# A change to a kernel

A Trainium2 kernel in raw Bass. Each change is traced through the code before it is run; then its result is given, and at the end why.

## The inputs

From the reference program:

~~~python
D_MODEL = 1024
BATCH = 1
SEQ = 512
DEPTH = 2
GRID_W = 64
CTX_LEN = 256
HEAD_DIM = 64
MIX_HALF = D_MODEL // 2
N_MOD = 9
D_FF = ((8 * D_MODEL // 3 + 127) // 128) * 128
EPS = 1e-6
ROPE_THETA = 10000.0
NEG = -1e30
N_EVEN = (DEPTH + 1) // 2
N_ODD = DEPTH // 2
A_HEADS = MIX_HALF // HEAD_DIM
A_KV_HEADS = A_HEADS // 4
WINDOW = 128
A_BLOCK = 128
A_W = A_HEADS * HEAD_DIM
A_KV = A_KV_HEADS * HEAD_DIM
B_GROUPS = MIX_HALF // HEAD_DIM
B_CHUNK = 128
B_W = B_GROUPS * HEAD_DIM
EVEN_SPLIT = [A_W, A_W + A_KV, A_W + 2 * A_KV, A_W + 2 * A_KV + B_W]
EVEN_IN = A_W + 2 * A_KV + 2 * B_W
EVEN_MIX = A_W + B_W
POOL_WINDOWS = (2, 4, 8, 16)
C_GROUPS = len(POOL_WINDOWS)
C_W = MIX_HALF
C_GROUP_W = C_W // C_GROUPS
D_HEADS = MIX_HALF // HEAD_DIM
D_W = D_HEADS * HEAD_DIM
NA_ROWS = 8
NA_COLS = 16
ODD_SPLIT = [C_W, C_W + D_W, C_W + 2 * D_W]
ODD_IN = C_W + 3 * D_W
ODD_MIX = C_W + D_W
DEPTH_2 = 1
HEAD_DIM_2 = 128
DN_HEADS = D_MODEL // 256
CONV_WIDTH = 4
CHUNK = 64
def setup_inputs(seed=0):
    out = dict(first_inputs(seed))
    for name, value in second_inputs(seed + 1).items():
        if name != "x":
            out[name + "_2"] = value
    return out
def setup_inputs(seed=0):
    import zlib
    import numpy as np
    out = dict(_drawn_inputs(seed))
    spreads = {}
    factors = {'ctx': 2.836,
     'a_q_gain': 8.0,
     'a_k_gain': 8.0,
     'a_sink': 8.0,
     'b_v_gain': 7.67,
     'b_bias': 3.44,
     'c_scale': 2.851,
     'd_q_gain': 8.0,
     'd_k_gain': 8.0,
     'd_rpb': 8.0,
     'norm_w_2': 5.685,
     'dn_dt_bias_2': 8.0,
     'dn_norm_w_2': 8.0,
     'q_norm_w_2': 8.0,
     'k_norm_w_2': 8.0}
    for name, (base, spread) in spreads.items():
        noise = np.random.default_rng([zlib.crc32(name.encode()), seed]).standard_normal(out[name].shape)
        drawn = base * np.exp(spread * noise) if base else spread * noise
        out[name] = jnp.asarray(drawn.astype(out[name].dtype))
    for name, factor in factors.items():
        out[name] = (out[name] * factor).astype(out[name].dtype)
    return out
~~~

## The kernel

This version passes the check below. Parts that the changes do not touch are left out, as marked.

~~~python
import concourse.bass as bass
from concourse import mybir
import math
import numpy as np
from contextlib import ExitStack
P = 128
D = 1024
KD = D // P
TX, TC = 512, 256
T = TX + TC
TZ = T + 2
ZROW = T + 64
SHIFT = T
# ... lines 14 to 26 left out
HF = TX - P
# ... lines 28 to 115 left out
def build(nc, t):
# ... lines 117 to 123 left out
    with ctx:
# ... lines 125 to 129 left out
        def sb(name, at, shape, dt=f32):
# ... lines 131 to 172 left out
        rsum = small("rsum", [4])
        esink = small("esink", [4])
        rinv = small("rinv", [4])
# ... lines 176 to 447 left out
        for at in [(PROD[0].n, 0), (PROD[1].n, 0)]:
# ... lines 449 to 624 left out
        def drain_row(dve, stage, n, dst, lead=0):
            dve.wait_ge(tile_done, done(n))
            for g, s, e, a in stage.parts:
                to = TC if g == 0 else 0
                ins = nc.vector.tensor_tensor(dst[:, lead + s:lead + e], acc(n, a, a + e - s),
                                              rf[:, to:to + e - s], ALU.mult)
            if stage.biased:
                link(dve, "dve", ins)
                for g, s, e, a in stage.parts:
                    ins = nc.vector.tensor_scalar(dst[:, lead + s:lead + e], dst[:, lead + s:lead + e],
                                                  acc(n, SHIFT + g, SHIFT + g + 1), None, ALU.add)
            ins.then_inc(drained, 1)
# ... lines 637 to 1039 left out
        def formed_dve(dve, f, up, pairs):
            late = []
            for k, n in enumerate(up.n):
# ... lines 1043 to 1059 left out
                def hidden_lo(k, jj, half):
# ... lines 1061 to 1065 left out
                    ins = nc.vector.tensor_tensor(fhidl[:, k, at], val[:, half, 0:HF], fhidh[:, k, at], ALU.subtract)
                    if not half:
                        ins.then_inc(hid_done, 1)
# ... lines 1069 to 1125 left out
                for part, col in ((slice(0, TC), HF + 1), (slice(TC, HF), HF)):
                    ins = nc.vector.scalar_tensor_tensor(val[:, 0, part], val[:, 0, part], shift[:, col:col + 1],
                                                         gate[:, 0, part], ALU.subtract, ALU.mult)
                ins.then_inc(f_read, 1)
# ... lines 1130 to 1228 left out
        def ffn_dve(dve, f):
            k, layer, s = NORM_OF_FFN[f], f // 2, 2 * (f % 2)
            tok = ffn_parts(f)[0][0].tokens
            for up, down, pairs in ffn_parts(f):
                def hidden(n, j):
                    jj, b = j // 2, j // 2 % 2
                    p, gate = scr[:, 2 + b, 0:tok], scr[:, b, 0:tok]
                    if f == 3 and TILES[n].unnormed:
# ... lines 1237 to 1239 left out
                        ins = nc.vector.tensor_tensor(p if j % 2 else gate, acc(n, TC, T), rf[:, TC:T], ALU.mult)
# ... lines 1241 to 1243 left out
                        link(dve, "dve", ins)
                        dve.wait_ge(silu_done, pairs + jj + 1)
                        ins = nc.vector.scalar_tensor_tensor(p, p, acc(n, SHIFT, SHIFT + 1), gate, ALU.add, ALU.mult)
                    elif f < 3:
# ... lines 1248 to 1251 left out
                        ins = nc.vector.tensor_tensor(to, acc(n, 0, T), rf[:, 0:T], ALU.mult)
# ... lines 1253 to 1255 left out
                        link(dve, "dve", ins)
                        dve.wait_ge(silu_done, pairs + jj + 1)
                        for g, _, _, a in up.parts:
                            part = slice(a, a + (TX, TC)[g])
                            ins = nc.vector.scalar_tensor_tensor(p[:, part], p[:, part],
                                                                 acc(n, SHIFT + g, SHIFT + g + 1), gate[:, part],
                                                                 ALU.add, ALU.mult)
                    else:
# ... lines 1264 to 1267 left out
                        ins = nc.vector.tensor_tensor(p, gate, acc(n, 0, tok), ALU.mult)
                    ins.then_inc(drained, 1)
# ... lines 1270 to 1290 left out
        def link(eng, name, ins):
            chain[name] = chain.get(name, 0) + 1
            ins.then_inc(S(name + "_chain"), 1)
            eng.wait_ge(S(name + "_chain"), chain[name])
# ... lines 1295 to 1339 left out
        def mod_finish(dve, layer, kind, c, both, ins):
            m = mod[:, layer, kind, c, 0:both]
            if kind % 3 == 1:
                link(dve, "dve", ins)
                ins = nc.vector.scalar_tensor_tensor(amul[:, layer, kind // 3, c, 0:both], m, 1.0,
                                                     bc(ngain[:, layer, kind // 3, c], [P, 4, both]),
                                                     ALU.add, ALU.mult)
            elif kind in (2, 8):
                link(dve, "dve", ins)
                ins = nc.vector.tensor_scalar(m, m, 0.5, None, ALU.mult)
            ins.then_inc(mod_done, 1)
# ... lines 1351 to 1538 left out
        def head_reciprocals(dve, gr):
            dve.wait_ge(hn_sd, gr.number + 1)
            nc.vector.reciprocal(gr.rr[:, 0, 0:gr.total], gr.rr[:, 0, 0:gr.total]).then_inc(hn_r, 1)
# ... lines 1542 to 1560 left out
        at_qk, at_s, at_e, at_p, at_t, at_pc, at_pv, at_o = [S("att_" + x) for x in
            ("scores", "scores_read", "exp", "probs", "transposed", "probs_t", "pv", "out")]
        O0, PT0 = 3072, 2048
        class Unit:
# ... lines 1565 to 1568 left out
            def probs(self, c, w):
                return self.s[:, self.i % 2, c:c + w]
# ... lines 1571 to 1581 left out
        def att_pe(pe, name, fill):
            us = units[name]
            for i in range(len(us) + 2):
                if i < len(us):
                    u = us[i]
                    if i >= 1:
                        pe.wait_ge(at_s, u.u)
                    for q, k, c, w in u.keys:
                        last = nc.tensor.matmul(u.scores(c, w), q, k, start=True, stop=True)
                    last.then_inc(at_qk, 1)
                if 1 <= i < len(us) + 1:
                    u = us[i - 1]
                    pe.wait_ge(at_p, u.u + 1)
                    if u.i >= 1:
                        pe.wait_ge(at_pc, u.u)
                    for j in range(len(u.vals)):
                        last = nc.tensor.transpose(psum[:, PT0 + j * P:PT0 + (j + 1) * P],
                                                   u.probs(j * P, P), ident[:])
                    last.then_inc(at_t, 1)
                if i > 1:
                    u = us[i - 2]
                    pe.wait_ge(at_pc, u.u + 1)
                    if u.i >= 1:
                        pe.wait_ge(at_o, u.u)
                    for j, v in enumerate(u.vals):
                        last = nc.tensor.matmul(u.sums(), v, u.pt[:, u.u % 2, j * P:(j + 1) * P],
                                                start=j == 0, stop=j == len(u.vals) - 1)
                    last.then_inc(at_pv, 1)
                fill(att_fills(name)[i])
        def att_act(act, name, fill):
            us = units[name]
            for i in range(len(us) + 2):
                if 1 <= i < len(us) + 1:
                    u = us[i - 1]
                    act.wait_ge(at_t, u.u + 1)
                    if u.i >= 2:
                        act.wait_ge(at_pv, u.u - 1)
                    nc.scalar.activation(u.pt[:, u.u % 2, 0:len(u.vals) * P],
                                         psum[:, PT0:PT0 + len(u.vals) * P], ACT.Copy).then_inc(at_pc, 1)
                if i < len(us):
                    u = us[i]
                    w, k = len(u.vals) * P, u.u % 4
                    act.wait_ge(at_s, u.u + 1)
                    nc.scalar.activation(u.probs(0, w), u.probs(0, w), ACT.Exp, bias=nmx[:, k:k + 1],
                                         accum_out=rsum[:, k:k + 1]).then_inc(at_e, 1)
                fill(att_fills(name)[i])
        def att_dve(dve, name, fill, settle):
            us = units[name]
            def scale_scores(u):
                w, k = len(u.vals) * P, u.u % 4
                dve.wait_ge(at_qk, u.u + 1)
                if u.i > 1:
                    dve.wait_ge(at_t, u.u - 1)
                for c, cw, m, scale in u.segs:
                    ins = nc.vector.scalar_tensor_tensor(u.probs(c, cw), u.scores(c, cw), scale, m,
                                                         ALU.mult, ALU.add)
                link(dve, "dve", ins)
                link(dve, "dve", nc.vector.reduce_max(nmx[:, k:k + 1], u.probs(0, w), AX.X))
                nc.vector.tensor_scalar(nmx[:, k:k + 1], nmx[:, k:k + 1], -1.0, None, ALU.mult).then_inc(at_s, 1)
            def divide(u):
                w, k = len(u.vals) * P, u.u % 4
                dve.wait_ge(at_e, u.u + 1)
                link(dve, "dve", nc.vector.reciprocal(rinv[:, k:k + 1], rsum[:, k:k + 1]))
                nc.vector.tensor_scalar(u.probs(0, w), u.probs(0, w), rinv[:, k:k + 1], None,
                                        ALU.mult).then_inc(at_p, 1)
            for i in range(len(us) + 2):
                settle()
                if i < len(us):
                    scale_scores(us[i])
                fill(att_fills(name)[i])
                if i < len(us):
                    divide(us[i])
                if i > 1:
                    u = us[i - 2]
                    dve.wait_ge(at_pv, u.u + 1)
                    nc.vector.tensor_copy(u.out, u.output()).then_inc(at_o, 1)
        ev_loaded, ev_mask_in = consts, S("masks_loaded")
        EV_IN = 16 * len(const_loads) + 48
        EQ, EU, EO = ST["ev_qkv"], ST["ev_uv"], ST["ev_out"]
        e_sq, e_sum, e_root, e_r, e_spr, e_kn, e_rot, e_part, e_rope = [S("ev_" + x) for x in
            ("sq", "sum", "root", "r", "spread", "k_normed", "rotated", "rot_parts", "roped")]
        e_perm, v_tr, v_cp, v_sq, v_sum, v_gained = [S(x) for x in
# ... lines 1664 to 1674 stand in the diff
            def __init__(self, *stages):
                self.units = [(s, k, q) for s in stages for k in range(s.tiles) for q in range(s.chunks)]
                self.at, self.late = 0, []
            def take(self, count, within=False):
                part = self.units[self.at:self.at + count]
                if within:
                    part = [u for u in part if u[:2] == part[0][:2]]
                self.at += len(part)
                return part
            def left(self):
                return self.at < len(self.units)
            def finished(self):
                late, self.late = self.late, []
                return late
        def even_pool(pool):
            pool.wait_ge(tile_done, done(EQ.n[0] - 1))
            pool.dma_start(ropea[:], t["c_ropea"]).then_inc(ev_loaded, 16)
            pool.dma_start(wst[:], t["wst"]).then_inc(ev_loaded, 16)
            pool.dma_start(bbias[:], t["bbias"]).then_inc(ev_loaded, 16)
# ... lines 1694 to 1704 stand in the diff
                r = self.r = slice(hd % 2 * 64, hd % 2 * 64 + 64)
                self.beside = slice(64 - r.start, 128 - r.start)
                g, s = hd // 4, slice(n * P, (n + 1) * P)
                self.place = zq[:, hd % 2 * 2 + n % 2, :]
                lo, hi = (max(n - 1, 0), min(n + 1, 3)) if n < 4 else (0, -1)
                self.local = (hi - lo + 1) * P
                self.keys = [((kh[:, g, TX:T], kl[:, g, TX:T]), 256, 256)]
                if self.local:
                    near = slice(lo * P, (hi + 1) * P)
                    self.keys.append(((kh[:, g, near], kl[:, g, near]), 512, self.local))
                self.own_s = 1024 if u < SECOND_S or u % 2 else 0
                self.masks, self.mask_pe = None, []
                if u >= SECOND_S:
                    self.mask_pe = [(512, 0)] * (0 < n < 4) + [(512 + (n > 0) * P + P, P)] * (n < 3)
                elif n in (1, 2):
                    self.masks = (self.scores(512, 3 * P).rearrange("p (a k) -> p a k", a=3)[:, 0:3:2, :],
                                  ev_mask[:].rearrange("p (a k) -> p a k", a=2))
                elif n < 4:
                    self.masks = (self.scores(512 + (n == 0) * P, P), ev_mask[:, (n == 0) * P:(n == 0) * P + P])
                tiles = [4, 5] + list(range(lo, hi + 1))
                self.vals = [vdup[:, x, g, hd % 2, :] for x in tiles]
                self.c0, self.w, self.k = 256, len(tiles) * P, u % 4
                self.factor = 12 + 12 * (hd // 2) + 2 * n + hd % 2
                self.query, self.pair_out = ev[r, QROW + hd // 2, s], ev[:, QROW + hd // 2, s]
            def scores(self, c, w):
                return psum[:, self.own_s + c:self.own_s + c + w]
            def probs(self):
                return ev_s[:, self.u % 2, 0:self.w]
        SECOND_S = 32
        EUNITS = [EvenUnit(12 * m + 2 * n + j, 2 * m + j, n) for m in range(4) for n in range(6) for j in range(2)]
        NE = total["u"] = len(EUNITS)
        EV_TURNS = 5
        def at(first, later):
            return {(5 * k - 5 + later if k else first): k for k in range(8)}
        DRAIN, CUBE, TANH, GELU = at(-3, 0), at(-2, 1), at(-2, 2), at(-1, 3)
        VV_SQUARE, VV_GAIN, VV_SUM = [{i: k for i, k in x.items() if k < 4} for x in (at(-1, 3), at(0, 4), at(1, 5))]
        VV_ROOT = 15
        VV_STEPS = {16 + a: a for a in range(6)}
        MIX_STEPS = {34 + s: s for s in range(12)}
        CAT_ROWS = [QROW, QROW + 1, QROW + 2, UROW, UROW + 1, UROW + 2, UROW + 3, QROW + 3]
        CAT_CHUNKS = [4, 5, 6, 0, 1, 2, 3, 7]
        CAT_STEPS = {31: 0, 33: 1, 38: 2, 42: 3, 44: 4, 47: 5, 48: 6}
        def chunks_at(i):
            return (1, 2, 1, 2, 2)[(i - 1) % 5] if i else 2
        def item_sums(pe, row, at, pick, sem, sq):
            for a in range(6):
                c = E_SUM + at + a * pick.shape[-1]
                last = token_sums(c, sq[:, a * P:(a + 1) * P], pick)
            last.then_inc(sem, 1)
        def qk_sums(pe, i):
            pe.wait_ge(e_sq, i + 1)
            if i:
                pe.wait_ge(e_root, i)
            if i < 2:
                item_sums(pe, KROW + i, 6 * i, sel64[:, 18:19], e_sum, esq[:, i % 2])
            else:
                item_sums(pe, QROW + i - 2, 12 * i - 12, sel64[:, 18:20], e_sum, esq[:, i % 2])
        def vv_sums(pe, m):
            pe.wait_ge(v_sq, m + 1)
            if m == 0:
                pe.wait_ge(e_root, 6)
            item_sums(pe, VVROW + m, 64 + 12 * m, sel64[:, 18:20], v_sum, esq[:, m % 2])
        def qk_square(act, i):
            row = KROW + i if i < 2 else QROW + i - 2
            act.wait_ge(drained, DR[EQ.n[row]])
            if i >= 2:
                act.wait_ge(e_sum, i - 1)
            nc.scalar.activation(esq[:, i % 2], ev[:, row, :], ACT.Square).then_inc(e_sq, 1)
        def qk_root(act, i):
            act.wait_ge(e_sum, i + 1)
            if i < 2:
                nc.scalar.activation(er[:, 6 * i:6 * i + 6], psum[:, E_SUM + 6 * i:E_SUM + 6 * i + 6], ACT.Sqrt,
                                     bias=eps_c[:, 0:1], scale=1.0 / 64).then_inc(e_root, 1)
            else:
                c = 12 * i - 12
                nc.scalar.activation(er[:, c:c + 12], psum[:, E_SUM + c:E_SUM + c + 12], ACT.Sqrt,
                                     bias=eps_c[:, 2:3], scale=1.0).then_inc(e_root, 1)
        def qk_factor(dve, i):
            dve.wait_ge(e_root, i + 1)
            if i < 2:
                nc.vector.reciprocal(er[:, 6 * i:6 * i + 6], er[:, 6 * i:6 * i + 6]).then_inc(e_r, 1)
            else:
                c = 12 * i - 12
                link(dve, "dve", nc.vector.reciprocal(er[:, c:c + 12], er[:, c:c + 12]))
                nc.vector.tensor_scalar(er[:, 48 + c:60 + c], er[:, c:c + 12], -1.0, None, ALU.mult).then_inc(e_r, 1)
        def k_spread(pe, i):
            pe.wait_ge(e_r, i + 1)
            if i:
                pe.wait_ge(e_kn, i)
# ... lines 1794 to 1798 left out
        def k_norm(dve, i):
            dve.wait_ge(e_spr, i + 1)
            nc.vector.scalar_tensor_tensor(ev[:, KROW + i, :], ev[:, KROW + i, :], cols[:, AK:AK + 1],
                                           psum[:, E_SPR:E_SPR + T], ALU.mult, ALU.mult).then_inc(e_kn, 1)
        ROTATIONS = [QROW, KROW, KROW + 1, QROW + 1, QROW + 2, QROW + 3]
        def rotate(pe, j):
            row = ROTATIONS[j]
            if row < 2:
                pe.wait_ge(e_kn, row + 1)
# ... lines 1808 to 1811 left out
            else:
                pe.wait_ge(e_perm, 1)
# ... lines 1814 to 1869 left out
        def beside_dve(dve, run, i, count):
# ... lines 1871 to 1886 left out
            if i == VV_ROOT + 1:
                dve.wait_ge(e_root, 7)
                link(dve, "dve", nc.vector.reciprocal(vr[:], vr[:]))
# ... lines 1890 to 1917 left out
                                            wst[:, 2 * m + g, :], start=True, stop=True)
            last.then_inc(mx_mm, 1)
        def mix_dve(dve, s):
            a, first = s % 6, s // 6 * 2
            mix = psum[:, E_MIX:E_MIX + 256].rearrange("p (m n) -> p m n", m=2)
            dve.wait_ge(mx_mm, s + 1)
            link(dve, "dve", nc.vector.tensor_tensor(mb[:], mix, bbias[:, first:first + 2], ALU.add))
            u = ev[:, UROW + first:UROW + first + 2, a * P:(a + 1) * P]
            nc.vector.scalar_tensor_tensor(u, mb[:], 0.5, u, ALU.mult, ALU.mult).then_inc(mx_d, 1)
        CAT_PARTS = ((0, TX, TC), (TX, T, 0))
        def cat_hi(act, j):
            c, row = CAT_CHUNKS[j], CAT_ROWS[j]
            if row >= UROW:
                act.wait_ge(mx_d, 6 if c < 2 else 12)
            else:
                act.wait_ge(at_o, 12 * (c - 4) + 12)
            for s, e, to in CAT_PARTS:
                last = nc.scalar.activation(zh[:, c, to:to + e - s], ev[:, row, s:e], ACT.Copy)
            last.then_inc(ev_cat_hi, 1)
        def cat_lo(dve, j):
            c, row = CAT_CHUNKS[j], CAT_ROWS[j]
            dve.wait_ge(ev_cat_hi, j + 1)
            for s, e, to in CAT_PARTS:
                last = nc.vector.tensor_tensor(zl[:, c, to:to + e - s], ev[:, row, s:e],
                                               zh[:, c, to:to + e - s], ALU.subtract)
            last.then_inc(ev_cat_lo, 1)
        def even_pe(pe):
            def border(k):
                if k == 2:
                    qk_sums(pe, 0)
                if k == 3:
                    qk_sums(pe, 1)
                if k == 4:
                    k_spread(pe, 0)
                    rotate(pe, 0)
                if k == 5:
                    qk_sums(pe, 2)
            products(pe, EQ, zh, zl, **beside_first(pe, 1), then=border)
            run = Along(EU)
            for turn in range(EV_TURNS):
                if turn == 0:
                    k_spread(pe, 1)
                    rotate(pe, 1)
                    qk_sums(pe, 3)
                if turn == 1:
                    pe.wait_ge(e_kn, 2)
                    for a in range(6):
                        last = nc.tensor.transpose(psum[:, E_VT + a * P:E_VT + (a + 1) * P],
                                                   ev[:, VROW, a * P:(a + 1) * P], ident[:])
                    last.then_inc(v_tr, 1)
                    rotate(pe, 2)
                    qk_sums(pe, 4)
                if turn == 2:
                    rotate(pe, 3)
                    qk_sums(pe, 5)
                if turn == 3:
                    rotate(pe, 4)
                if turn == 4:
                    rotate(pe, 5)
                chunks_pe(pe, run, 3)
            pe.wait_ge(v_cp, 1)
            pe.wait_ge(ek_lo, EK_LO + 1)
            pe.wait_ge(drained, all_drained(EQ))
            pe.wait_ge(ev_mask_in, 16)
            def score(i):
                u = EUNITS[i]
                pe.wait_ge(zq_lo, i + 1)
                if u.hd == 4:
                    pe.wait_ge(ek_lo, EK_LO + 2)
                if i == SECOND_S:
                    pe.wait_ge(drained, all_drained(EU))
                elif i:
                    pe.wait_ge(at_e, i if i < SECOND_S else i - 1)
                for (k_hi, k_lo), c, w in u.keys:
                    masks = u.mask_pe if c == 512 else []
                    nc.tensor.matmul(u.scores(c, w), u.place, k_hi, start=True, stop=False)
                    last = nc.tensor.matmul(u.scores(c, w), u.place, k_lo, start=False, stop=not masks)
                    for at, m in masks:
                        last = nc.tensor.matmul(u.scores(at, P), ident[:], ev_mask[:, m:m + P], start=False,
                                                stop=(at, m) == masks[-1])
# ... lines 1998 to 2004 stand in the diff
                    last = nc.tensor.transpose(psum[:, E_PT + j * P:E_PT + (j + 1) * P],
                                               u.probs()[:, j * P:(j + 1) * P], ident[:])
                last.then_inc(at_t, 1)
            def values(i):
                pair = EUNITS[i:i + 2]
                pe.wait_ge(at_pc, i + 2)
                if i >= 2:
                    pe.wait_ge(at_o, i)
                tiles = len(pair[0].vals)
                for j in range(tiles):
                    for u in pair:
                        last = nc.tensor.matmul(psum[u.r, E_OUT:E_OUT + P], u.vals[j],
                                                ev_pt[:, u.u % 2, j * P:(j + 1) * P],
                                                start=j == 0, stop=j == tiles - 1)
                last.then_inc(at_pv, 2)
            for i in range(SECOND_S + 1):
                score(i)
                chunks_pe(pe, run, chunks_at(i))
                if i in VV_SUM:
                    vv_sums(pe, VV_SUM[i])
                if i >= 3 and i % 2:
                    values(i - 3)
                if i >= 1:
                    transposes(i - 1)
                if i in VV_STEPS:
                    vv_rows_pe(pe, VV_STEPS[i])
            score(SECOND_S + 1)
            for i in range(SECOND_S + 1, NE + 2):
                if i + 1 < NE:
                    score(i + 1)
                if i % 2:
                    values(i - 3)
                if i <= NE:
                    transposes(i - 1)
                if i in MIX_STEPS:
                    mix_pe(pe, MIX_STEPS[i])
            def chunk_there(q):
                pe.wait_ge(ev_cat_lo, CAT_CHUNKS.index(q) + 1)
            products(pe, EO, zh, zl, ready=chunk_there)
        def even_act(act):
            def along(n, k):
                if k == 0:
                    norm_logs(act, 1)
                    norm_roots(act, 1)
                if k in (3, 4, 6):
                    qk_root(act, {3: 0, 4: 1, 6: 2}[k])
                if k != 2:
                    qk_square(act, k if k < 2 else k - 1)
            act_tiles(act, EQ, along)
            run = Along(EU)
            def query_hi(i):
                u = EUNITS[i]
                return nc.scalar.activation(u.place[u.r], u.query, ACT.Copy)
            for turn in range(EV_TURNS):
                if turn < 3:
                    qk_root(act, turn + 3)
                beside_act(act, run, turn - EV_TURNS, 3)
                if turn in (2, 3):
                    act.wait_ge(e_rope, turn)
                    nc.scalar.activation(kh[:, turn - 2, :], ev[:, KROW + turn - 2, :], ACT.Copy).then_inc(ek_hi, 1)
                if turn == 3:
                    for i in range(4):
                        last = query_hi(i)
                    last.then_inc(eq_hi, 1)
            for i in range(NE + 2):
                if i < NE:
                    u = EUNITS[i]
                    act.wait_ge(at_s, i + 1)
                    nc.scalar.activation(u.probs(), u.scores(u.c0, u.w), ACT.Exp, bias=nmx[:, u.k:u.k + 1],
                                         scale=er[:, u.factor:u.factor + 1],
                                         accum_out=rsum[:, u.k:u.k + 1]).then_inc(at_e, 1)
                    nc.scalar.activation(esink[:, u.k:u.k + 1], cols[:, SINK + u.hd:SINK + u.hd + 1], ACT.Exp,
                                         bias=nmx[:, u.k:u.k + 1]).then_inc(at_sink, 1)
                if 1 <= i < NE - 3:
                    act.wait_ge(at_qk, i)
                    query_hi(i + 3)
                if 1 <= i <= NE:
                    u = EUNITS[i - 1]
                    act.wait_ge(at_t, i)
                    if i >= 3:
                        act.wait_ge(at_pv, (i - 1) // 2 * 2)
                    nc.scalar.activation(ev_pt[:, u.u % 2, 0:u.w], psum[:, E_PT:E_PT + u.w], ACT.Copy).then_inc(at_pc, 1)
                if i >= 3 and i % 2:
                    u = EUNITS[i - 3]
                    act.wait_ge(at_pv, i - 1)
                    nc.scalar.activation(u.pair_out, psum[:, E_OUT:E_OUT + P], ACT.Copy).then_inc(at_o, 2)
                beside_act(act, run, i, chunks_at(i))
                if i in CAT_STEPS:
                    cat_hi(act, CAT_STEPS[i])
            cat_hi(act, 7)
            form_act(act, 2, EO)
        def even_dve(dve):
            def along(n, k):
                if k == 2:
                    dve.wait_ge(n_r, 2)
                    nc.vector.tensor_scalar(permqe[:], perm_a[:], cols[:, AQ:AQ + 1], None, ALU.mult).then_inc(e_perm, 1)
                    link(dve, "dve", nc.vector.tensor_scalar(nsinks[:], cols[:, SINK:SINK + 8], -1.0, None, ALU.mult))
                if k in (3, 4):
                    qk_factor(dve, k - 3)
                if k == 5:
                    k_norm(dve, 0)
                    rope(dve, 0)
                if k == 6:
                    qk_factor(dve, 2)
            drain_to(dve, EQ, ev, norm=1, then=along)
            def maximum(i):
                u = EUNITS[i]
                m = nmx[:, u.k:u.k + 1]
                dve.wait_ge(at_qk, i + 1)
                if u.masks:
                    link(dve, "dve", nc.vector.tensor_tensor(u.masks[0], u.masks[0], u.masks[1], ALU.add))
                link(dve, "dve", nc.vector.reduce_max(m, u.scores(u.c0, u.w), AX.X))
                nc.vector.tensor_scalar(m, m, er[:, 48 + u.factor:49 + u.factor], nsinks[:, u.hd:u.hd + 1],
                                        ALU.mult, ALU.min).then_inc(at_s, 1)
            run = Along(EU)
            for turn in range(EV_TURNS):
                if turn == 0:
                    k_norm(dve, 1)
                rope(dve, turn + 1)
                if turn == 1:
                    dve.wait_ge(v_tr, 1)
                    for d in range(2):
                        last = nc.vector.tensor_copy(vdup[:, :, :, d, :], psum[:, E_VT:E_VT + T]
                                                     .rearrange("p (a g d) -> p a g d", a=6, g=2))
                    last.then_inc(v_cp, 1)
                if 1 <= turn <= 3:
                    qk_factor(dve, turn + 2)
                if turn == EV_TURNS - 1:
                    dve.wait_ge(e_r, 6)
                    dve.wait_ge(ev_mask_in, 16)
                    maximum(0)
                beside_dve(dve, run, turn - EV_TURNS, 3)
                if turn >= 3:
                    g = turn - 3
                    dve.wait_ge(ek_hi, EK_HI + g + 1)
                    nc.vector.tensor_tensor(kl[:, g, :], ev[:, KROW + g, :], kh[:, g, :], ALU.subtract).then_inc(ek_lo, 1)
            def divide(i):
                u = EUNITS[i]
# ... lines 2143 to 2150 stand in the diff
                if 1 <= i <= NE:
                    divide(i - 1)
                if 1 <= i < SECOND_S:
                    maximum(i)
                if i - 1 in VV_STEPS:
                    vv_rows_dve(dve, VV_STEPS[i - 1])
                if i - 1 in MIX_STEPS:
                    mix_dve(dve, MIX_STEPS[i - 1])
                beside_dve(dve, run, i, chunks_at(i - 1) if i else 0)
                if i - 1 in CAT_STEPS:
                    cat_lo(dve, CAT_STEPS[i - 1])
            cat_lo(dve, 7)
            dve.wait_ge(mod_done, 12)
            form_dve(dve, 2, EO, lambda c, g: mod[:, 0, 5, c, g:g + 1])
        OX, OKV0, OKV, OO = ST["od_in_x"], ST["od_in_kv0"], ST["od_in_kv"], ST["od_out"]
        od_loaded, OD_IN = consts, EV_IN + 32
        nb_in = [S("nb_or_swa_loaded0"), S("nb_or_swa_loaded1")]
        q_padded = S("odd_query_padded")
        pool_in, pool_mm, pool_cp = S("pooled"), S("pool_sum"), S("pool_copied")
        o_sq, o_sum, o_factors, o_rep, o_spr, o_kn, o_vals, o_cat_hi, o_cat_lo = [S("odd_" + x) for x in
            ("sq", "sum", "factors", "repeated", "spread", "k_normed", "values_turned", "cat_hi", "cat_lo")]
        O_S, O_PT, O_AUX, O_OUT = (2048, 512), 2560, 3072, (3584, 1536)
        POOL_AT = (2048, 2560, 3584, 2048)
        GW, GH = 64, 8
        def rows_first(ap):
            return ap.rearrange("p (r c) -> p r c", c=GW)
        def columns_first(ap):
            return ap.rearrange("p (c r) -> p r c", r=GH)
        def query_tile(ap, n):
            return ap[:, n * P:(n + 1) * P]
        OD_BEFORE = (2, 1, 1, 1, 1)
        OD_CHUNKS = [2] * 18 + [1] * 6
        class OddUnit:
            def __init__(self, i):
                self.i, self.u, self.hd, self.n = i, total["u"] + i, i // 4, i % 4
                self.pair = i >= len(OD_CHUNKS) + 2
                self.second = i > len(OD_CHUNKS) + 2
                self.m, self.k = self.hd // 2, self.u % 4
                self.r = slice(self.hd % 2 * 64, self.hd % 2 * 64 + 64)
                k = okv[:, self.m, :]
                if self.n < 3:
                    at, self.bias = self.n * P, nbias[:, self.hd % 2, 0:512]
                    self.keys = [(k[:, at:at + 256], 0, 256), (k[:, TX:T], 256, 256)]
                    tiles = (self.n, self.n + 1, 4, 5)
                else:
                    self.bias = nbias[:, self.hd % 2, 256:768]
                    self.keys = [(k[:, TX:T], 0, 256), (k[:, 0:P], 256, P), (k[:, 3 * P:TX], 256 + P, P)]
                    tiles = (4, 5, 0, 3)
                v = self.m * P + self.r.start
                self.vals = [ovt[:, a, v:v + 64] for a in tiles]
                self.half = slice(64 * (i % 2), 64 * (i % 2) + 64)
                self.query = query_tile(ox[:, self.m if self.hd % 2 else 4 + self.m, :], self.n)
                if self.n < 3:
                    self.out = [(0, 64 + self.n * P, P)]
                else:
                    self.out = [(0, 448, 64), (64, 0, 64)]
                self.scale = orr[:, 8 * self.m + 2 * self.n + self.hd % 2:8 * self.m + 2 * self.n + self.hd % 2 + 1]
            def scores(self):
                at = O_S[self.pair and self.i % 2]
                return psum[:, at:at + 512]
            def probs(self):
                return od_s[:, self.i % 3, :]
            def sums(self):
                at = O_OUT[self.pair and self.i // 2 % 2]
                return psum[self.half, at:at + P]
        OUNITS = [OddUnit(i) for i in range(32)]
        NO = len(OUNITS)
        OU0 = total["u"]
        total["u"] += NO
        NU_ODD = total["u"]
        assert sum(OD_BEFORE) + sum(OD_CHUNKS) == OKV.tiles * KD
        OD_END = [next(i for i in range(24) if sum(OD_BEFORE) + sum(OD_CHUNKS[:i + 1]) >= KD * (k + 1))
                  for k in range(OKV.tiles)]
        def od_chunks(i):
            return OD_CHUNKS[i] if i < len(OD_CHUNKS) else 0
        OD_DRAIN = {e + 1: k for k, e in enumerate(OD_END)}
        K_SQUARE, K_SUM, K_FACTOR, K_SPREAD, K_LATER = [
            {e + a: k // 2 + 1 for k, e in enumerate(OD_END) if k % 2 == 0} for a in (2, 3, 4, 5, 6)]
        V_TURN, V_LATER = [{max(OD_END[2 * m] + 7, OD_END[2 * m + 1] + 2) + a: m + 1 for m in range(3)}
                           for a in (0, 1)]
# ... lines 2231 to 2307 left out
        def od_reciprocal(dve, k):
            dve.wait_ge(o_factors, roots(k))
            nc.vector.reciprocal(od_factors(k), od_factors(k)).then_inc(o_factors, 1)
# ... lines 2311 to 2373 left out
        def odd_pe(pe):
# ... lines 2375 to 2417 left out
            def transposes(i):
                u = OUNITS[i]
                pe.wait_ge(at_p, u.u + 1)
                if i:
                    pe.wait_ge(at_pc, u.u)
                for j in range(4):
                    last = nc.tensor.transpose(psum[:, O_PT + j * P:O_PT + (j + 1) * P],
                                               u.probs()[:, j * P:(j + 1) * P], ident[:])
# ... lines 2426 to 2472 left out
        def odd_act(act):
# ... lines 2474 to 2497 left out
            for i in range(NO + 3):
                if i < NO:
                    u = OUNITS[i]
                    act.wait_ge(at_s, u.u + 1)
                    nc.scalar.activation(u.probs(), u.probs(), ACT.Exp, bias=nmx[:, u.k:u.k + 1],
                                         accum_out=rsum[:, u.k:u.k + 1]).then_inc(at_e, 1)
# ... lines 2504 to 2510 left out
                if i >= 4 and i % 2 == 0:
                    act.wait_ge(at_pv, OU0 + i - 2)
                    for u in OUNITS[i - 4:i - 2]:
                        for c, to, w in u.out:
                            ins = nc.scalar.activation(ox[u.r, 4 + u.m, to:to + w], u.sums()[:, c:c + w], ACT.Copy)
                    ins.then_inc(at_o, 2)
# ... lines 2517 to 2545 left out
        def odd_dve(dve):
            link(dve, "dve", nc.vector.tensor_scalar(cols[:, DK:DK + 1], cols[:, DK:DK + 1], cols[:, DQ:DQ + 1], 0.125,
                                                     ALU.mult, ALU.mult))
            def drain_columns(stage, n, dst, turned=0):
                dve.wait_ge(tile_done, done(n))
                for g, s, e, a in stage.parts:
                    x, to, f = acc(n, a, a + e - s), dst[:, s:e], rf[:, TC:T] if g == 0 else rf[:, 0:TC]
                    if g:
                        ins = nc.vector.tensor_tensor(to, x, f, ALU.mult)
                        continue
                    x, to, f = rows_first(x), columns_first(to), rows_first(f)
                    for first, end in ((turned, GW), (0, turned))[:1 + (turned > 0)]:
                        at = (first - turned) % GW
                        ins = nc.vector.tensor_tensor(to[:, :, at:at + end - first], x[:, :, first:end],
                                                      f[:, :, first:end], ALU.mult)
                link(dve, "dve", ins)
                for g, s, e, a in stage.parts:
                    ins = nc.vector.tensor_scalar(dst[:, s:e], dst[:, s:e], acc(n, SHIFT + g, SHIFT + g + 1), None,
                                                  ALU.add)
                ins.then_inc(drained, 1)
# ... lines 2566 to 2603 left out
            def scale_scores(u):
# ... lines 2605 to 2610 left out
                link(dve, "dve", nc.vector.scalar_tensor_tensor(u.probs(), u.scores(), u.scale, u.bias,
                                                                ALU.mult, ALU.add))
                link(dve, "dve", nc.vector.reduce_max(m, u.probs(), AX.X))
                nc.vector.tensor_scalar(m, m, -1.0, None, ALU.mult).then_inc(at_s, 1)
            def divide(u):
                r = slice(u.k, u.k + 1)
                dve.wait_ge(at_e, u.u + 1)
                link(dve, "dve", nc.vector.reciprocal(rinv[:, r], rsum[:, r]))
                nc.vector.tensor_scalar(u.probs(), u.probs(), rinv[:, r], None, ALU.mult).then_inc(at_p, 1)
# ... lines 2620 to 2665 left out
        BETA, SPX, SPM, SPE, GG, EAL, NAB = 0, 1, 2, 3, 4, 5, 6
        SM = 7
        def along_pe(pe, run, count, then=None):
# ... lines 2669 to 2927 left out
        def dn_pair_dve(dve, pair, fill):
# ... lines 2929 to 2931 left out
            def done(ins, name, a):
                ins.then_inc(dd.sem, 1)
# ... lines 2934 to 3105 left out
        def dn_dve(dve):
            dve.wait_ge(tile_done, done(DI.n[0] - 1))
            link(dve, "dve", nc.vector.memset(dn[:, :, 0:4], 0.0))
            def conv(n, m):
# ... lines 3110 to 3116 left out
                for j in range(1, 4):
                    ins = nc.vector.scalar_tensor_tensor(c, dn[:, m, 1 + j:1 + j + TX], wconv[:, m, j:j + 1], c,
                                                         ALU.mult, ALU.add)
                    if j < 3:
                        link(dve, "dve", ins)
                ins.then_inc(conv_d, 1)
# ... lines 3123 to 3151 left out
            ins = nc.vector.tensor_tensor(row(GG), row(SPX), mid(dncol[:, EAL, 0:4], 4), ALU.mult)
            ins.then_inc(gates_d, 1)
# ... lines 3154 to 3575 left out
    j, at = i // 32, i % 32 * 16 + i // 32 * 4
# ... lines 3577 to 3585 left out
    same = q // 64 == k // 64
# ... lines 3587 to 3616 left out
        for j, (at, pairs) in enumerate(PARTS[i]):
# ... lines 3618 to 3672 left out
~~~

## The check

Each version is built for the chip and then run in the instruction-level simulator with its race detector on. The run must end, and the outputs must be finite and agree with the reference within bounds. A version can fail by a data race, a semaphore race, a deadlock, NaN or inf, wrong values, a read of memory that it has not written, or a refusal by the build. The simulator fills memory that was never written with NaN and refuses most reads of bytes that still belong to an earlier tile.

## Change 1, to the kernel above

~~~diff
--- before.py
+++ after.py
@@ -1664,11 +1664,12 @@
             ("ev_perm", "v_transposed", "v_copied", "vv_sq", "vv_sum", "vv_gained")]
         g_sq, g_cube, g_tanh, g_done = [S(x) for x in ("gelu_sq", "gelu_cube", "gelu_tanh", "gelu_done")]
         at_sink, zq_lo = S("att_sink"), S("ev_query_lo")
-        ek_hi, eq_hi, ek_lo = e_sq, e_sq, e_kn
+        ek_hi, eq_hi, ek_lo, ev_scaled = e_sq, e_sq, e_kn, e_perm
         EK_HI, EQ_HI, EK_LO = 6, 9, 2
         vv_tr, vv_cp, mx_mm, mx_d, ev_cat_hi, ev_cat_lo = [S(x) for x in
             ("vv_transposed", "vv_copied", "mix_sum", "mix_done", "ev_cat_hi", "ev_cat_lo")]
         E_SUM, E_SPR, E_ROT, E_VT, E_S, E_PT, E_OUT, E_MIX = 3584, 2048, 3072, 2048, 1024, 2048, 3072, 3584
+        SCALED = 1
         KROW, VROW, QROW, VVROW, UROW = 0, 2, 3, 7, 11
         GELU_CUBE, GELU_IN = 0.044715, math.sqrt(2 / math.pi)
         class Along:
@@ -1694,11 +1695,19 @@
             pool.wait_ge(n_sum, 2)
             pool.dma_start(ev_mask[:], t["c_ev_mask"]).then_inc(ev_mask_in, 16)
             for i, u in enumerate(EUNITS):
+                if 4 <= i < SECOND_S + 4:
+                    pool.wait_ge(ev_scaled, SCALED + i - 3)
                 if i < 4:
                     pool.wait_ge(eq_hi, EQ_HI)
                 else:
                     pool.wait_ge(at_pc, i - 3)
                 nc.gpsimd.tensor_tensor(u.place[u.beside], u.query, u.place[u.r], ALU.subtract).then_inc(zq_lo, 1)
+                if 3 <= i < SECOND_S + 3:
+                    divided = EUNITS[i - 3]
+                    pool.wait_ge(zq_lo, i + 1)
+                    pool.wait_ge(at_p, i - 2)
+                    nc.gpsimd.tensor_scalar(divided.probs(), divided.probs(), rinv[:, divided.k:divided.k + 1], None,
+                                            ALU.mult).then_inc(ev_scaled, 1)
         class EvenUnit:
             def __init__(self, u, hd, n):
                 self.u, self.hd, self.n = u, hd, n
@@ -1998,7 +2007,10 @@
                 last.then_inc(at_qk, 1)
             def transposes(i):
                 u = EUNITS[i]
-                pe.wait_ge(at_p, i + 1)
+                if i < SECOND_S:
+                    pe.wait_ge(ev_scaled, SCALED + i + 1)
+                else:
+                    pe.wait_ge(at_p, i + 1)
                 if i >= 1:
                     pe.wait_ge(at_pc, i)
                 for j in range(len(u.vals)):
@@ -2143,8 +2155,11 @@
                 r = slice(u.k, u.k + 1)
                 dve.wait_ge(at_sink, i + 1)
                 link(dve, "dve", nc.vector.tensor_tensor(rsum[:, r], rsum[:, r], esink[:, r], ALU.add))
-                link(dve, "dve", nc.vector.reciprocal(rinv[:, r], rsum[:, r]))
-                nc.vector.tensor_scalar(u.probs(), u.probs(), rinv[:, r], None, ALU.mult).then_inc(at_p, 1)
+                ins = nc.vector.reciprocal(rinv[:, r], rsum[:, r])
+                if i >= SECOND_S:
+                    link(dve, "dve", ins)
+                    ins = nc.vector.tensor_scalar(u.probs(), u.probs(), rinv[:, r], None, ALU.mult)
+                ins.then_inc(at_p, 1)
             for i in range(NE + 2):
                 if SECOND_S <= i < NE:
                     maximum(i)
~~~

### Trace

1. The diff, hunk by hunk.
 - Hunk 1 makes `ev_scaled` an alias of `e_perm` and adds `SCALED = 1`. No new semaphore or buffer.
 - Hunk 2, `even_pool`: adds a wait on `ev_scaled` for trips 4 to 35. On trips 3 to 34 it adds waits on `zq_lo` and `at_p`, then a GpSimd `tensor_scalar` on `EUNITS[i - 3].probs()` (`ev_s` slot u%2) with `rinv` column u%4.
 - Hunk 3, PE `transposes`: units 0 to 31 wait on `ev_scaled` instead of `at_p`; units 32 to 47 are unchanged.
 - Hunk 4, DVE `divide`: units 0 to 31 end at the reciprocal, which carries `at_p`; units 32 to 47 keep link and multiply.

2. Names and operand legality. `e_perm` is unpacked above the alias, and `SECOND_S` is a constant bound before these functions can run over `EUNITS`, whose list follows it. The new instruction reads and writes `ev_s[:, u%2, 0:w]`. PE takes that as the transpose's data operand, and PE reads only SBUF, so `ev_s` is SBUF. `rinv` comes from `small(...)` and already served DVE as a [P,1] scalar; GpSimd's prohibition concerns PSUM, which is not touched. In and out are the same slice and the same partitions, so each Q7 core stays on its own sixteen. The DVE form had the same arguments. Nothing printed makes the operand illegal.

3. The aliased count. Could `pe.wait_ge(e_perm, 1)` in `rotate` be met by a Pool increment? The DVE makes one increment on `permqe` at `along`, k == 2, so the value is 1. Pool's first increment follows `pool.wait_ge(at_p, 1)`. That needs `divide(0)`, which needs the exp, `maximum(0)` with `at_qk >= 1`, and so `score(0)`. `score(0)` comes after every `rotate` call in PE program order. All visible waits for 1 are therefore past before the value reaches 2. The DVE increment also precedes `at_p` through that same PE wait. The unprinted part of the rotation code cannot be inspected; the printed waits do not collide.

4. Counts by hand.
 - Trip 3: sub for unit 3 raises `zq_lo` to 4; Pool waits 4, then `at_p >= 1`, scales unit 0, `ev_scaled` = 2. `transposes(0)` waits 1+0+1 = 2.
 - Trip 4: wait 1+4-3 = 2, then `at_pc >= 1`, sub for unit 4, `zq_lo` 5, `at_p >= 2`, scales unit 1, value 3. `transposes(1)` waits 3.
 - Trip 20: waits 18, scales unit 17, value 19; `transposes(17)` waits 19.
 - Trip 34: waits 32, scales unit 31, value 33; `transposes(31)` waits 33. Trip 35 waits 33.
 - Trips 36 to 47 have neither addition.
 `at_p` still gets one increment per unit, so `transposes(32)` waiting 33 matches unit 32's DVE multiply. The counts agree at both borders, and each Pool increment is waited on before the next.

5. Deadlock question: does Pool now hold back a query the PE needs before it can reach the transpose? `score(j)` needs `zq_lo >= j+1`; `transposes(j-1)` follows it on the same trip. That transpose needs Pool trip j+2, whose sub needs `at_pc >= j-1`, meaning unit j-2.
 - j=1: `score(1)` needs `zq_lo` 2, available before any scale. `transposes(0)` needs trip 3, which needs `divide(0)`: DVE trip 1, before `maximum(1)`. No dependence on `transposes(0)`.
 - j=3: `transposes(2)` needs trip 5: `at_pc >= 2` from `transposes(1)`, one PE trip earlier, and `divide(2)`.
 - ACT gives `at_pc` for unit j-2 on its trip j-1, after exp(j-1) and `query_hi(j+2)`. The latter waits `at_qk >= j-1`. All of these are earlier than `transposes(j-1)`, which itself already waited `at_pc >= j-1`.
 No cycle in the steady part.

6. The border at 32. On PE trip 32, `score(32)` needs `zq_lo` 33 from Pool trip 32, which needs `at_pc >= 29` and then nothing later. `transposes(31)` needs Pool trip 34: `at_pc >= 31` and `at_p >= 32`. `divide(31)` runs on DVE trip 32 after `maximum(32)`, which needs `at_qk` 33 from `score(32)`, issued before that transpose. `score(33)` needs `zq_lo` 34, from trip 33. On PE trip 33, `score(34)` needs `zq_lo` 35, whose sub on trip 34 precedes the scale. Pool trip 35 needs `at_pc >= 32`, which follows `transposes(31)` and ACT; `score(35)` comes after that on PE. The look-ahead switch does not close a loop.

7. First read of `probs` and `rinv` by Pool. The exp writes `probs` and raises `at_e`; the `esink` activation follows on ACT and raises `at_sink`. `divide` waits `at_sink >= i+1`, and ScalarE's queue is strict FIFO as the Trainium skill's PSUM page states. The DVE then links the add and raises `at_p` on the completing reciprocal. Pool's `at_p >= i-2` for unit i-3 means count unit+1, so both inputs exist. The removed link after the reciprocal guarded a DVE read of `rinv`; that read has moved behind `at_p` itself. The link after the add stays, which the skill's vector page requires for a same-engine read after write.

8. Reuse of `ev_s`. Exp(i+2) overwrites slot i%2. On ACT trip i+1, `act.wait_ge(at_t, i+1)` precedes it; `at_t` follows `transposes(i)`, which waited for Pool's scale of unit i. So both the Pool write and the PE read end before the overwrite. Example: exp(2) follows `at_t >= 1`, after `ev_scaled` 2. Unit 32 against unit 30 goes the same way through `at_t >= 31`.

9. Reuse of `rinv` and `rsum`. `divide(4)` rewrites column 0. It waits `at_sink >= 5`, raised after exp(4), which follows `at_t >= 3` and hence Pool's scale of unit 0. `rsum` column 0 is rewritten by that same exp(4), and the `at_t` chain includes `at_p`, raised by the reciprocal that read it. Closed at the four-column depth; later units keep the same spacing.

10. Pool neighbours. The skill's GPSIMD page warns that consecutive Pool instructions do not bar the eight cores from one another. The sub crosses partitions (`u.beside` from `u.r`), so that matters in principle. Between sub and scale stands `pool.wait_ge(zq_lo, i + 1)`; between scale and next sub stands the `ev_scaled` wait. The two also touch different buffers, `zq` and `ev_s`. The sub's older guard `at_pc >= i-3` is kept.

11. Knowledge lost by PE from dropping `at_p` on early units: `ev_scaled` is raised by an instruction issued after Pool waited on the same unit's `at_p`. All earlier DVE work remains ordered before the transposes; the only DVE instruction gone is the moved multiply, which `ev_scaled` covers. Values are unchanged: probabilities times the same reciprocal, once per unit.

12. Weighing. No fault follows from the printed lines. The riskiest new access is Pool's in-place scale of `ev_s` against exp two units later, closed by `act.wait_ge(at_t, i)` together with `pe.wait_ge(ev_scaled, SCALED + i + 1)`. The remaining doubt is an unprinted use of `e_perm`. The forecast is that the version passes.

Verdict before the run: it passes the check (chance of passing: 89 in 100).

### Result

The version passed the check. It also gave the right result on a Trainium2 chip.

## Why change 1 passed

A near version failed with a data race:

~~~text
RaceCondition: Serialization hazard (Pool instruction with Q7 core 0 reading SBUF partitions 64-79 then Pool instruction with Q7 core 4 reading SBUF partitions 64-79): the earlier instruction is Pool instruction #23 and engine Pool is only synchronized with Pool instructions through #20 when the current instruction issues; two Q7 cores both reading, or both writing, the same 16 SBUF partitions at the same time can corrupt data and hang the Pool engine (seen on trn2 hardware). Make the Pool engine wait for the earlier instruction's completion before it issues the current one.
Earlier instruction:
[cut]
~~~

From that version to this one:

~~~diff
--- before.py
+++ after.py
@@ -1696,4 +1696,6 @@
             pool.dma_start(ev_mask[:], t["c_ev_mask"]).then_inc(ev_mask_in, 16)
             for i, u in enumerate(EUNITS):
+                if 4 <= i < SECOND_S + 4:
+                    pool.wait_ge(ev_scaled, SCALED + i - 3)
                 if i < 4:
                     pool.wait_ge(eq_hi, EQ_HI)
@@ -1703,4 +1705,5 @@
                 if 3 <= i < SECOND_S + 3:
                     divided = EUNITS[i - 3]
+                    pool.wait_ge(zq_lo, i + 1)
                     pool.wait_ge(at_p, i - 2)
                     nc.gpsimd.tensor_scalar(divided.probs(), divided.probs(), rinv[:, divided.k:divided.k + 1], None,
~~~

The rule comes from the message: two Q7 cores must not both read, or both write, the same 16 partitions at once, whatever the bytes. A Pool instruction's cores are counted from its operand's start partition. The GPSIMD page adds that consecutive Pool instructions are no barrier between cores.

For odd `hd`, `u.query` and `u.place[u.r]` start at partition 64, so core 0 reads 64-79. The added `tensor_scalar` spans all partitions, so core 4 reads 64-79. The message names that pairing. The earlier instruction is likely trip 3's subtract (unit 3, odd), followed by unit 0's scale: `at_p >= 1` shows Pool only that unit 0's subtract finished.

`pool.wait_ge(zq_lo, i + 1)` waits for the same trip's subtract before the scale. `pool.wait_ge(ev_scaled, SCALED + i - 3)` states the other direction, where an even unit's subtract writes 64-79, or an odd unit's reads 64-79, with core 0 after the scale's core 4: 2 on trip 4, 33 on trip 35. The kept `pool.wait_ge(at_pc, i - 3)` already implies it, because `transposes(i - 4)` waits for the same `ev_scaled` count before that copy is made. The `zq_lo` wait is therefore the one that removes the reported hazard (neither wait was run alone).

Before the change, subtracts alone used cores 0-3, and each block of 16 partitions always fell to the same core, so they did not clash.

The trace in hindsight. The forecast was right, and step 10 decided it by naming the `zq_lo` wait; the `ev_scaled` wait that it also names repeats an order that the `at_pc` guard already gives. Its remark that the two "touch different buffers" is true but gives no protection, since this rule goes by partitions. Step 12 put the `ev_s` reuse first; the near run points to the core overlap.

Step 5 is false in a detail: `transposes(j-1)` "itself already waited `at_pc >= j-1`". The code waits on `ev_scaled` first and on `at_pc` after it. No cycle follows, because that `at_pc` value comes from `transposes(j-2)` and other work that does not wait for `transposes(j-1)`.

The counts 2, 19 and 33 recount correctly. Step 3 rested partly on left-out lines; the pass shows no semaphore race on `e_perm` in this run.

To carry over. When a full-partition GpSimd instruction is put among GpSimd instructions whose operands start at partition 64, map cores to partitions for each and check for a completion wait in both directions, direct or through a chain of other engines, even when the buffers differ.
